# A change to a kernel

A Trainium2 kernel in Tile. Each change is traced through the code before it is run; then its result is given, and at the end why.

## The inputs

From the reference program:

~~~python
D_MODEL = 1024
BATCH = 1
SEQ = 256
DEPTH = 2
N_EVEN = (DEPTH + 1) // 2
N_ODD = DEPTH // 2
EPS = 1e-6
CONV_W = 3
HG_HEADS = 4
HG_DK = 128
HG_DV = 128
HG_WIDTH = HG_HEADS * HG_DK
HG_CHUNK = 64
SC_WIDTH = D_MODEL - HG_WIDTH
SC_GROUPS = 8
AB_SIZES = (HG_WIDTH,) * 4 + (SC_WIDTH,) * 3
AB_IN = sum(AB_SIZES)
NSA_HEADS = 16
NSA_KV = 4
NSA_HPG = NSA_HEADS // NSA_KV
NSA_DH = D_MODEL // NSA_HEADS
CMP_LEN = 32
CMP_STRIDE = 16
CMP_HIDDEN = 256
SEL_BLOCK = 64
SEL_TOPN = 16
WINDOW = 512
NSA_QB = 64
NSA_SIZES = (NSA_HEADS * NSA_DH, 3 * NSA_HEADS) + (NSA_KV * NSA_DH,) * 6
NSA_IN = sum(NSA_SIZES)
REL_BUCKETS = 32
REL_MAX_DIST = 1024
D_FF = 2816
kernel_name = 'hybrid_hgrn2_shortconv_nsa_convffn_adaln'
_drawn_inputs = setup_inputs
def setup_inputs(seed: int = 0) -> dict:
    key = jax.random.key(seed)
    keys = iter(jax.random.split(key, 40))
    def nrm(shape, scale):
        return jax.random.normal(next(keys), shape, jnp.float32) * scale
    D = D_MODEL
    return {
        'x': nrm((BATCH, SEQ, D), 1.0),
        'c': nrm((BATCH, D), 1.0),
        'mod_w': nrm((DEPTH, D, 6 * D), 0.5 * D ** -0.5),
        'mod_b': nrm((DEPTH, 6 * D), 0.02),
        'norm_mix_g': 1.0 + nrm((DEPTH, D), 0.02),
        'norm_ffn_g': 1.0 + nrm((DEPTH, D), 0.02),
        'ab_w_in': nrm((N_EVEN, D, AB_IN), D ** -0.5),
        'ab_w_out': nrm((N_EVEN, HG_WIDTH + SC_WIDTH, D), (HG_WIDTH + SC_WIDTH) ** -0.5),
        'hgrn_lb_logits': nrm((N_EVEN + 1, HG_WIDTH), 0.1),
        'hgrn_onorm_g': 1.0 + nrm((N_EVEN, HG_DV), 0.02),
        'sconv_w': nrm((N_EVEN, CONV_W, SC_WIDTH), CONV_W ** -0.5),
        'nsa_w_in': nrm((N_ODD, D, NSA_IN), D ** -0.5),
        'nsa_w_out': nrm((N_ODD, NSA_HEADS * NSA_DH, D), (NSA_HEADS * NSA_DH) ** -0.5),
        'nsa_cmp_pos_k': nrm((N_ODD, CMP_LEN, NSA_DH), 0.02),
        'nsa_cmp_pos_v': nrm((N_ODD, CMP_LEN, NSA_DH), 0.02),
        'nsa_cmp_w1_k': nrm((N_ODD, CMP_LEN * NSA_DH, CMP_HIDDEN), (CMP_LEN * NSA_DH) ** -0.5),
        'nsa_cmp_w2_k': nrm((N_ODD, CMP_HIDDEN, NSA_DH), CMP_HIDDEN ** -0.5),
        'nsa_cmp_w1_v': nrm((N_ODD, CMP_LEN * NSA_DH, CMP_HIDDEN), (CMP_LEN * NSA_DH) ** -0.5),
        'nsa_cmp_w2_v': nrm((N_ODD, CMP_HIDDEN, NSA_DH), CMP_HIDDEN ** -0.5),
        'rel_bias': nrm((REL_BUCKETS, NSA_HEADS), 0.5),
        'ffn_w_up': nrm((DEPTH, D, 2 * D_FF), D ** -0.5),
        'ffn_conv_w': nrm((DEPTH, CONV_W, D_FF), CONV_W ** -0.5),
        'ffn_w_down': nrm((DEPTH, D_FF, D), D_FF ** -0.5),
        'final_norm_g': 1.0 + nrm((D,), 0.02),
    }
def setup_inputs(seed=0):
    import zlib
    import numpy as np
    out = dict(_drawn_inputs(seed))
    spreads = {}
    factors = {'norm_mix_g': 5.046,
     'norm_ffn_g': 28.279,
     'hgrn_lb_logits': 4.025,
     'hgrn_onorm_g': 64.0,
     'nsa_cmp_pos_k': 200.0,
     'nsa_cmp_pos_v': 200.0,
     'nsa_cmp_w1_k': 56.801,
     'nsa_cmp_w2_k': 58.605,
     'final_norm_g': 24.775,
     'nsa_cmp_w1_v': 14.307,
     'rel_bias': 64.0,
     'nsa_w_in': 3.348,
     'nsa_w_out': 3.095,
     'nsa_cmp_w2_v': 3.914}
    for name, (base, spread) in spreads.items():
        noise = np.random.default_rng([zlib.crc32(name.encode()), seed]).standard_normal(out[name].shape)
        drawn = base * np.exp(spread * noise) if base else spread * noise
        out[name] = jnp.asarray(drawn.astype(out[name].dtype))
    for name, factor in factors.items():
        out[name] = (out[name] * factor).astype(out[name].dtype)
    return out
~~~

## The kernel

This version passes the check below. Parts that the changes do not touch are left out, as marked.

~~~python
from contextlib import ExitStack, contextmanager
import numpy as np
import concourse.bass as bass
import concourse.tile as tile
from concourse import mybir
from concourse._compat import with_exitstack
F32 = mybir.dt.float32
F32R = mybir.dt.float32r
I32 = mybir.dt.int32
AF = mybir.ActivationFunctionType
OP = mybir.AluOpType
AX = mybir.AxisListType
PSUM = bass.MemoryType.PSUM
DRAM = bass.MemoryType.DRAM
P = 128
D = 1024
KD = D // P
S = 256
FF = 2816
KF = FF // P
# ... lines 21 to 27 stand in the diff
NKEY = 528
NCMP = 15
MASKED = (1, 2, 4, 8, 16)
BUCKET_STARTS = list(range(1, 17)) + [21, 27, 35, 46, 59, 77, 99, 128, 166, 216]
# ... lines 32 to 44 stand in the diff
NWTS = (2 * 1024 * 6144 + 1024 * 3584 + 1024 * 1024 + 1024 * (2560 + 128) + 1024 * 1024 + 2 * 1024 * 5632
        + 2 * 2816 * 1024 + 2 * 2048 * 256)
def shape_constants():
    s, t = np.arange(P)[:, None], np.arange(P)[None, :]
    masks = [(s // (2 * h) == t // (2 * h)) & (s % (2 * h) < h) & (t % (2 * h) >= h) for h in MASKED]
    masks.append(s == t)
# ... lines 51 to 53 left out
    bucket = np.searchsorted(np.asarray(BUCKET_STARTS), np.maximum(dist, 0), side="right")
    hot = np.zeros((33, TAB), np.float32)
    hot[bucket[dist >= 0], y[dist >= 0]] = 1.0
    hot[32, dist < 0] = 1.0
    f = np.zeros((P, 2 * P + 5), np.float32)
    f[:, :P] = np.eye(P, dtype=np.float32)
    f[:, P:2 * P] = f[:, P - 1::-1]
    f[:, 2 * P] = np.arange(P) <= 96
# ... lines 62 to 81 stand in the diff
    def __init__(self, nc, pools, wts, plan):
        self.nc, self.pools, self.wts, self.plan = nc, pools, wts, plan
        self.dry = plan is None
        self.loads, self.subs = ([], []) if self.dry else plan
        self.free = [b for _, b in pools]
        self.tiles, self.halves, self.later = {}, {}, []
        self.at = self.nload = self.nsub = self.nsplit = 0
        self.left = [sum(1 for s in self.subs if s[0] == i) for i in range(len(self.loads))]
    def pump(self, first=None):
        if self.dry:
            return
        for i, (kind, off, n, what) in enumerate(self.loads[:first]):
            if i in self.tiles:
                continue
            if not self.free[kind == "e"]:
                break
            self._dma(i)
    def _dma(self, i):
        kind, off, n, what = self.loads[i]
        pool, bufs = self.pools[kind == "e"]
        t = pool.tile([P, 512 if kind == "e" else 2048], F32, name="raw_" + kind, tag="raw" + "e" * (kind == "e"), bufs=bufs)
        self.nc.sync.dma_start(t[:, :n], self.wts[off:off + P * n].rearrange("(p n) -> p n", p=P))
        self.tiles[i] = t
        self.free[kind == "e"] -= 1
    def load(self, kind, n, *what):
        i = self.nload
        self.nload += 1
        if self.dry:
            self.loads.append((kind, self.at, n, what))
            self.at += P * n
            self.left.append(0)
# ... lines 113 to 118 left out
    def done(self, i):
        self.free[self.loads[i][0] == "e"] += 1
        self.pump()
    def _split(self, j, lo_later=False):
# ... lines 123 to 128 left out
        raw = self.tiles[i][:, k * n:(k + nk) * n]
        hi, lo = hi[:, :nk * n], lo[:, :nk * n]
        self.nc.scalar.activation(hi, raw, AF.Copy)
        self.halves[j] = [a.rearrange("p (k n) -> p k n", n=n) for a in (hi, lo)]
        self.later.append((j, i, lo, raw, hi))
        if not lo_later:
            self.lows(j)
    def lows(self, upto):
        while self.later and self.later[0][0] <= upto:
            _, i, lo, raw, hi = self.later.pop(0)
# ... lines 139 to 142 left out
    def ahead(self, upto, lo_later=False):
        while self.nsplit < min(upto + 1, len(self.subs)) and self.subs[self.nsplit][0] in self.tiles:
            self.nsplit += 1
            self._split(self.nsplit - 1, lo_later)
    def sub(self, i, k, nk, n, held=0):
        j = self.nsub
        self.nsub += 1
        if self.dry:
            self.subs.append((i, k, nk, n))
            self.left[i] = 99
            self._split(j)
        else:
            assert self.subs[j] == (i, k, nk, n)
            self.lows(self.nsplit)
            self.ahead(j + self.AHEAD - held)
        return self.halves.pop(j)
    def more(self, n, held=0):
        if not self.dry:
            self.ahead(min(self.nsplit + n - 1, self.nsub - held + self.AHEAD), True)
# ... lines 162 to 164 left out
def model(ctx, tc, xt, pack, wts, rel_bias, k_f, k_mask, k_hot, out, plan, got):
    nc = tc.nc
    pe, dve, act, pool, sp = nc.tensor, nc.vector, nc.scalar, nc.gpsimd, nc.sync
    ctx.enter_context(tc.manual_schedule())
    one = ctx.enter_context(tc.tile_pool(name="one", bufs=1))
    strm = ctx.enter_context(tc.tile_pool(name="strm", bufs=1))
    tmp = ctx.enter_context(tc.tile_pool(name="tmp", bufs=2))
    dram = ctx.enter_context(tc.tile_pool(name="dram", bufs=1, space=DRAM))
    hgx = ExitStack()
# ... lines 174 to 180 stand in the diff
    xT = one.tile([P, KD, S], F32, name="xT")
    kf = one.tile([P, 2 * P + 5], F32, name="kf")
    ident, flip, valid, diag4 = kf[:, :P], kf[:, P:2 * P], kf[:, 2 * P:2 * P + 1], kf[:64, 2 * P + 1:2 * P + 5]
    modb = [pk[:, C_MODB + 48 * l:C_MODB + 48 * l + 48] for l in range(2)]
    g_mix = [pk[:, C_GMIX + 8 * l:C_GMIX + 8 * l + 8] for l in range(2)]
# ... lines 186 to 191 left out
    dve.memset(one.tile([P, 40], F32, name="line"), 0.0)
    st = Stream(nc, ((strm, 6), (stp_pool, 12)), wts, plan)
    got.append(st)
    st.pump(1)
    x3 = xt.rearrange("p (k t) -> p k t", k=KD)
# ... lines 197 to 201 left out
    def table(f):
        act.activation(scr, epsc, f)
# ... lines 204 to 213 left out
    fg, kk, tq, qf = (t[:, i * 1024:(i + 1) * 1024].rearrange("p (a t) -> p a t", t=S)
                      for t in [hg.tile([P, KD * ZW], F32, name=n, tag=n, bufs=1) for n in ("fk", "qq")] for i in range(2))
    dve.memset(kk[:, 0, :], 0.0)
    cst = one.tile([P, KD, 32], F32, name="cst")
    dve.memset(cst, 0.0)
    ccol = one.tile([P, KD], F32, name="ccol")
    cb = one.tile([P, D], F32, name="cb")
    table(AF.Silu)
    act.activation(cst[:, :, 0], pk[:, C_C:C_C + 8], AF.Silu)
    act.activation(ccol, pk[:, C_C:C_C + 8], AF.Silu)
    def nop():
        pass
    def mod_half(l, qa, qb, tag="m"):
# ... lines 227 to 229 left out
        dst, bias = cols(modc[l]), cols(modb[l])
# ... lines 231 to 292 left out
    due, side, credit = [], [], [0.0]
    def defer(*fns):
        for i, f in enumerate(fns):
            if len(due) <= i:
                due.append([])
            due[i].append(f)
    def slot(n=0.0):
        if due:
            for f in due.pop(0):
                f()
        credit[0] = min(credit[0] + n, 2.0)
        while credit[0] >= 1.0 and side:
            f = side.pop(0)
            if f is nop:
                break
            credit[0] -= 1.0
            f()
    def settle():
        while due:
            slot()
# ... lines 313 to 319 left out
    class Group:
        def __init__(self, name, c0, X, natural=False, n=256, tag="g", acc=None, kind="w", rows=S):
            self.name, self.c0, self.X, self.natural, self.n, self.kind = name, c0, X, natural, n, kind
            if acc is not None:
                self.acc = acc
            elif len(tag) == 2:
                self.acc = [ps.tile([P, 1, rows], "pg", t) for t in tag]
            else:
                self.acc = ps.tile([P, 2, 256], "pg", tag)
            self.first = [True] * 2
            self.ms = (0, 1) if n > P or natural else (0,)
# ... lines 331 to 345 left out
        def sub(self, k, nk, held=0):
            return (k, nk) + tuple(st.sub(self.i, k - self.k0, nk, self.n, held))
        def chunk(self, s, k, m, passes=slice(0, 3)):
            Xh, Xl = self.X
            k0, _, hi, lo = s
            ms = slice(m * P, (m + 1) * P)
            if self.natural:
                for a, b in ((Xh, hi), (Xl, hi), (Xh, lo))[passes]:
                    self.mm(m, a[:, k, ms], b[:, k - k0, :])
            else:
                for a, b in ((hi, Xh), (hi, Xl), (lo, Xh))[passes]:
                    self.mm(m, a[:, k - k0, ms], b[:, k, :])
# ... lines 358 to 361 left out
        def run(self, k0=0, nk=KD, bg=0.0):
            self.load(k0, nk)
            for k in range(k0, k0 + nk, 4):
                s = self.sub(k, min(4, k0 + nk - k))
                slot(bg)
                self.all(s)
            return self.acc
    def load_all(Gs, k0, nk):
        i = st.load("w", len(Gs) * nk * 256, "w", Gs[0].name, k0, nk, Gs[0].c0, 256, len(Gs))
        for j, G in enumerate(Gs):
            G.i, G.k0 = i, k0 - j * nk
    def together(Ga, Gb, rest, bg=0.0):
        Ga.load(0, KD)
        Gb.load(0, KD)
        for k0 in (0, 4):
            both = ((Ga, Ga.sub(k0, 4, 0 if k0 else 3)), (Gb, Gb.sub(k0, 4, 1 if k0 else 3)))
            if k0:
                slot(2 * bg)
            else:
                rest(lambda k: st.more(REST[k - 4], 2))
            turns_ = [(k + p, k, p) for p in range(2) for k in range(k0, k0 + 4)]
            for _, k, p in sorted(turns_) + [(0, k, 2) for k in range(k0, k0 + 4)]:
                for G, s in both:
                    for m in G.ms:
                        G.chunk(s, k, m, slice(p, p + 1))
    nst = {"n": 0}
    def ms_mm(src, first, n=1):
        for t in range(2 * n):
            pe.matmul(nst["pm"][:, t % 2:t % 2 + 1], src[:, t * P:(t + 1) * P], mean1, start=(first and t == 0), stop=False,
                      skip_group_check=True)
    def squares(i):
        src = xT[:, 2 * i:2 * i + 2, :].rearrange("p a t -> p (a t)")
        if i == 0:
            nst["acc"] = tmp.tile([P, 512], F32, name="sqa", bufs=1)
            act.activation(nst["acc"], src, AF.Square)
        else:
            nst["sq"] = tmp.tile([P, 512], F32, name="sq", bufs=1)
            act.activation(nst["sq"], src, AF.Square)
            if i == 1:
                dve.tensor_tensor(nst["acc"], nst["acc"], nst["sq"], op=OP.add)
            if i == 2 and FOLD[nst["n"]]:
                a, q = nst["acc"], nst["sq"]
                dve.tensor_tensor(a, a, q, op=OP.add)
                dve.tensor_tensor(a[:, :S], a[:, :S], a[:, S:], op=OP.add)
    def last_square(k):
        sq = tmp.tile([P, S], F32, name="sql", bufs=2)
        dve.tensor_tensor(sq, xT[:, k, :], xT[:, k, :], op=OP.mult)
        return sq
# ... lines 410 to 420 stand in the diff
    def apply(H, ks, A, B, rb, after=None):
        hi, lo = H
        xs = {}
        def low(k):
            dve.scalar_tensor_tensor(lo[:, k, :], xs[k], B[:, k:k + 1], hi[:, k, :], op0=OP.add, op1=OP.subtract)
        for k in ks:
            xs[k] = tmp.tile([P, S], F32, name="xn", bufs=3)
            dve.scalar_tensor_tensor(xs[k], xT[:, k, :], A[:, k:k + 1], rb, op0=OP.mult, op1=OP.mult)
            act.activation(hi[:, k, :], xs[k], AF.Identity, bias=B[:, k:k + 1])
            if after:
                after(k)
            if k > ks[0]:
                low(k - 1)
        low(ks[-1])
    def new_h():
        return (tmp.tile([P, KD, S], F32R, name="hhi", bufs=1), tmp.tile([P, KD, S], F32R, name="hlo", bufs=1))
    def gain(A, sc, g, ks=slice(0, KD)):
        dve.scalar_tensor_tensor(A[:, ks], sc[:, ks], 1.0, g[:, ks], op0=OP.add, op1=OP.mult)
    def norm(sc, sh, g, early=0):
        A = tmp.tile([P, KD], F32, name="gA")
        gain(A, sc, g)
        H = new_h()
        r = rstd()
        st.more(early)
        rb = spread(r)
        fill()
# ... lines 447 to 453 stand in the diff
    def out_tail(G, subs, g):
# ... lines 455 to 461 stand in the diff
                    G.chunk(s, k, m)
            residual(6 + m, G.acc, g)
            nst[m] = last_square(6 + m)
            if m == 0 and fold:
                dve.tensor_tensor(nst["acc"][:, :S], nst["acc"][:, :S], nst[0], op=OP.add)
        fill()
        if fold:
            ms_mm(nst["acc"], True)
        else:
            ms_mm(nst["acc"], True, 2)
            ms_mm(nst["sq"], False, 2)
            ms_mm(nst[0], False)
        ms_mm(nst[1], False)
        nst["n"] += 1
        fill()
    class Early:
        def __init__(self, pool, tags, sc, sh, g):
            self.z = [pool.tile([P, KD, ZW], F32R, name=n, tag=t, bufs=1) for n, t in zip(("zh", "zl"), tags)]
            self.A, self.sh = tmp.tile([P, KD], F32, name="gA"), sh
            gain(self.A, sc, g)
            zh, zl = self.z
            b = sh[:, :, None].to_broadcast([P, KD, 2])
            act.activation(zh[:, :, S:S + 2], b, AF.Copy)
            dve.tensor_tensor(zl[:, :, S:S + 2], b, zh[:, :, S:S + 2], op=OP.subtract)
            self.X = [z[:, :, :S + 2] for z in self.z]
        def prep(self, *ks):
            zh, zl = self.z
            for k in ks:
                act.activation(zh[:, k, :S], xT[:, k, :], AF.Copy, scale=self.A[:, k:k + 1])
            for k in ks:
# ... lines 492 to 550 stand in the diff
            residual(2 * i + 1, acc, g)
        defer(res, lambda: squares(i))
    ab = ExitStack()
    ab.enter_context(ps.phase(g=3, b=2, a=1))
    table(AF.Sqrt)
    dve.memset(tmp.tile([P, 112], F32, name="line3", bufs=1), 0.0)
    H = new_h()
    dve.memset(tmp.tile([P, 48], F32, name="line2", bufs=1), 0.0)
    A = tmp.tile([P, KD], F32, name="gA")
    sh, sc = modc[0][:, 0:8], modc[0][:, 8:16]
    v = hg.tile([P, 2, HW], F32, name="v")
    msk = hg.tile([P, 6, P], I32, name="msk")
    def f_out(i, acc):
        sl = slice(2 * i, 2 * i + 2)
        def gates():
            for h in (2 * i, 2 * i + 1):
                dve.tensor_scalar(fg[:, h, :], fg[:, h, :], lb[:, 1, h:h + 1], lb[:, 0, h:h + 1], op0=OP.mult, op1=OP.add)
            dve.tensor_scalar(kk[:, sl, :], fg[:, sl, :], -1.0, 1.0, op0=OP.mult, op1=OP.add)
        defer(lambda: act.activation(fg[:, sl, :], acc, AF.Sigmoid), gates)
    def q_out(i, acc):
        sl = slice(2 * i, 2 * i + 2)
        def both():
            act.activation(qf[:, sl, :], acc, AF.Copy)
            dve.tensor_tensor(tq[:, sl, :], acc, fg[:, sl, :], op=OP.mult)
        defer(both)
    def v_out(i, acc):
        defer(lambda: act.activation(v[:, :, i * 256:(i + 1) * 256], acc, AF.Copy))
    gb = one.tile([P, KD], F32, name="gb")
    pw = ps.tile([P, 512], "pw", "g")
    def warm(n):
        for _ in range(n):
            pe.matmul(pw[:32, :256], cst[:, 0, :], kk[:, 0, :], start=True, stop=True)
    pcb = [ps.tile([P, 4, P], "pcb", "g") for _ in range(2)]
    for k in range(KD):
        pe.transpose(pcb[k // 4][:, k % 4, :], ccol[:, k:k + 1].to_broadcast([P, P]), ident)
    for h in range(2):
        act.activation(cb[:, h * 512:(h + 1) * 512], pcb[h].rearrange("p k n -> p (k n)"), AF.Copy)
    warm(WARM[0])
    sums, rows, turn, add = first_scales(0, A, gb)
    sums()
    sqs = []
    for i, (k, nk) in enumerate(XP):
        sq = (qf, tq, fg)[i // 2][:, 2 * (i % 2):2 * (i % 2) + nk, :].rearrange("p a t -> p (a t)")
        act.activation(sq, xT[:, k:k + nk, :].rearrange("p a t -> p (a t)"), AF.Square)
# ... lines 595 to 601 stand in the diff
    dve.tensor_tensor(sqs[1][:, :S], sqs[1][:, :S], sqs[1][:, S:], op=OP.add)
    dve.scalar_tensor_tensor(gb, modb[0][:, 8:16], 1.0, g_mix[0], op0=OP.add, op1=OP.mult)
    add()
    ms_mm(sqs[3], False)
    ms_mm(sqs[1], False)
    ms_mm(sqs[4], False)
    warm(WARM[1])
    pb = spread(rstd())
    rb0 = hg.tile([P, S], F32, name="rb0")
    def first_chunk():
        st.more(1)
        x0 = tmp.tile([P, S], F32, name="xn", bufs=3)
        dve.scalar_tensor_tensor(x0, xT[:, 0, :], A[:, 0:1], pb, op0=OP.mult, op1=OP.mult)
# ... lines 615 to 620 stand in the diff
         for t, (c0, nat) in zip("gggbba", ((HW, False), (HW + 256, False), (0, False), (256, False),
                                            (2 * HW, True), (2 * HW + 256, True)))]
    outs = [(f_out, 0), (f_out, 1), (q_out, 0), (q_out, 1), (v_out, 0), (v_out, 1)]
    def bounds():
        lbl = pk[:, C_LB:C_LB + 8]
# ... lines 626 to 631 left out
        dve.tensor_tensor(lb[:, 0, :], lbe[:, 0, :], lb[:, 2, :], op=OP.mult)
        dve.tensor_scalar(lb[:, 1, :], lb[:, 0, :], -1.0, 1.0, op0=OP.mult, op1=OP.add)
    lbe, lb = one.tile([P, 3, 4], F32, name="lbe"), one.tile([P, 3, 4], F32, name="lb")
    for c in range(KD):
        sums, rows, turn, add = first_scales(c + 1, A, gb) if c + 1 < KD else [nop] * 4
        loads = [st.load("e", 512, "w", "ab_in", c, 1, G[2 * p].c0, 256, 2) for p in range(3)]
        for p in range(3):
            hi, lo = st.sub(loads[p], 0, 2, 256, HELD_E[p])
            if c + 1 == KD and p:
                for n in (2 * p - 2, 2 * p - 1):
                    outs[n][0](outs[n][1], G[n].acc)
                    slot()
            order = (slice(0, 1), slice(2, 3), slice(1, 2)) if p == 0 else (slice(0, 3),)
            for passes in order:
                for j in range(2):
                    for m in range(2):
                        G[2 * p + j].chunk((c - j, 1, hi, lo), c, m, passes)
# ... lines 649 to 653 left out
            if p == 1:
                add()
                if c + 1 < KD:
                    apply(H, [c + 1], A, sh, rb0)
# ... lines 658 to 661 left out
    for n in (4, 5):
        outs[n][0](outs[n][1], G[n].acc)
    settle()
    stp.close()
    hg2 = hgx.enter_context(tc.tile_pool(name="hg2", bufs=1))
# ... lines 667 to 670 left out
    on = hg2.tile([P, 2, 4, P], F32, name="on")
# ... lines 672 to 675 left out
    def products(lhs, rhs, ls, rs):
        pp = ps.tile([P, 4, P], "pl", "b")
        for hd in range(4):
            pe.matmul(pp[:, hd, :], lhs[:, hd, ls * P:(ls + 1) * P], rhs[:, hd, rs * P:(rs + 1) * P], start=True, stop=True)
        return pp
# ... lines 681 to 686 left out
    def level(h):
        pps = [products(kk, tq, t, t) for t in range(2)]
        def after():
# ... lines 690 to 733 left out
    def o_out(hd):
        pt = ps.tile([P, S], "pt", "a")
# ... lines 736 to 744 left out
    after = [None]
    side.extend(mod_half(0, 4, 5) + mod_half(0, 8, 9) + mod_half(0, 6, 7))
    side[:0] = [nop] * 3
    def chained(G):
        G.load(0, KD)
        for k in (0, 4):
# ... lines 751 to 756 left out
            if chain:
                after[0] = chain.pop(0)()
        return G.acc
    def gc_out(i, acc):
        defer(lambda: act.activation(gcs[:, 2 * i:2 * i + 2, :], acc, AF.Copy))
    def sv_out(i, acc):
        sl = slice(2 * i, 2 * i + 2)
        ks = (2 * i, 2 * i + 1)
        def last():
            dve.tensor_tensor(gcs[:, sl, :], acc, gcs[:, sl, :], op=OP.mult)
            for k in ks:
                act.activation(cv[:, k, :], gcs[:, k, :], AF.Copy, scale=w_sc[:, 8 + k:9 + k])
        def taps():
            for d in (1, 2):
                for k in ks:
                    y = cv[:, k, :]
                    c = (2 - d) * 4 + k
                    dve.scalar_tensor_tensor(y[:, d:], gcs[:, k, :S - d], w_sc[:, c:c + 1], y[:, d:], op0=OP.mult,
                                             op1=OP.add)
        defer(last, taps)
    def gb_out(i, acc):
        sl = slice(2 * i, 2 * i + 2)
        so = slice(4 + 2 * i, 6 + 2 * i)
        def high():
            dve.tensor_tensor(cv[:, sl, :], acc, cv[:, sl, :], op=OP.mult)
            act.activation(oh[:, so, :], cv[:, sl, :], AF.Copy)
        defer(high, lambda: dve.tensor_tensor(ol[:, so, :], cv[:, sl, :], oh[:, so, :], op=OP.subtract))
    def g_out(i, acc):
        defer(lambda: act.activation(sg[:, 2 * i:2 * i + 2, :], acc, AF.Silu))
    for b, out_ in ((5, gc_out), (6, sv_out), (4, gb_out), (3, g_out)):
        for i in range(2):
            out_(i, chained(Group("ab_in", b * HW + i * 256, H)))
    G = [Group("ab_out", i * 256, (oh, ol), tag=("g", "g", "g", "bb")[i]) for i in range(4)]
    for i in range(4):
# ... lines 791 to 793 left out
        slot(AB_TICK)
# ... lines 795 to 798 left out
    def up_groups(l, *tags):
        return [Group(f"up{l}", c0, Z.X, tag=t, rows=S + 2) for c0, t in zip((0, FF), tags)]
    for i in range(4):
        if i % 2 == 0:
            load_all(G[i:i + 2], 0, 4)
# ... lines 804 to 822 stand in the diff
            def conv(i, acc):
                tt = ff.tile([P, 2, S], F32, name="tt", bufs=2)
                def taps():
                    for m in range(2):
                        k = 2 * i + m
                        act.activation(tt[:, m, :], acc[:, m, :], AF.Copy, scale=w_fc[l][:, 44 + k:45 + k])
                    for d in (1, 2):
                        for m in range(2):
                            c = (2 - d) * 22 + 2 * i + m
                            dve.scalar_tensor_tensor(tt[:, m, d:], acc[:, m, :S - d], w_fc[l][:, c:c + 1], tt[:, m, d:],
                                                     op0=OP.mult, op1=OP.add)
                defer(taps, lambda: act.activation(tt, tt, AF.Silu))
                return tt
            def gated(i, acc, tt):
                sl = slice(2 * i, 2 * i + 2)
                def high():
                    dve.tensor_tensor(tt, acc, tt, op=OP.mult)
                    act.activation(Ah[:, sl, :], tt, AF.Copy)
# ... lines 841 to 854 stand in the diff
                    gated(i, Gu.run(bg=UP_TICK), tt)
            g2 = modc[l][:, 40:48]
            for i in range(4):
                G = Group(f"down{l}", i * 256, (Ah, Al), tag="gg" if i == 3 else "g")
                G.run(0, 8, DOWN_TICK)
                G.run(8, 8, DOWN_TICK)
                if i < 3:
                    out_epilogue(i, G.run(16, 6, DOWN_TICK), g2)
                    if extra:
                        defer(lambda: None, lambda i=i: extra[0](i), lambda i=i: extra[1](i))
                else:
                    flush()
                    gap.extend(gaps[l])
# ... lines 868 to 874 stand in the diff
    ffn(0, nh)
    H, rest = norm(modc[1][:, 8:16], modc[1][:, 0:8], g_mix[1], EARLY[1])
    fx.close()
    nsx = ExitStack()
    ns = nsx.enter_context(tc.tile_pool(name="ns", bufs=1))
    nsx.enter_context(ps.phase(g=1))
    nsa = ExitStack()
    nsa.enter_context(ps.phase(h=3, a=2))
# ... lines 883 to 890 left out
    def queries(g, acc):
        Qs[g] = ns.tile([P, 4, S], F32R, name="Q", bufs=2)
        Q2 = Qs[g].rearrange("p (m e) t -> p m e t", e=2)
        for e in range(2):
            src = acc[64 * e:64 * e + 64]
            hi = rev(Q2[64 * e:64 * e + 64, :, e, :])
            act.activation(hi, src, AF.Copy, scale=0.125)
            dve.scalar_tensor_tensor(rev(Q2[64 - 64 * e:128 - 64 * e, :, e, :]), src, 0.125, hi, op0=OP.mult,
# ... lines 899 to 902 left out
    def scores(n):
        g, e = divmod(n, 4)
        q = Qs[g][:, e, :]
        s_ = [ps.tile([P, 512], "sc", "c") for _ in range(2)]
        for o, qq, ks in ((s_[1][:, :CS1], q[:, P:S], slice(0, CS1)), (s_[0], q[:, 0:P], slice(CS0, NKEY)),
                          (s_[1][:, CS1:CS1 + 16], q[:, 0:P], slice(CCM, CS0))):
            for i, K in enumerate((Kh, Kl)):
                pe.matmul(o, qq, K[:, g, ks], start=(i == 0), stop=(i == 1))
# ... lines 911 to 969 left out
    def values(pair):
        g, i = divmod(pair, 2)
        gs = slice(g * 64, (g + 1) * 64)
        if i == 0:
            po[g] = ps.tile([P, 2, S], "po", "o")
        tt = [Ts.pop(2 * pair + e) for e in range(2)]
        for n, (V, src, cols) in enumerate(((vs[:, 0, gs], slice(0, 256), slice(0, 256)),
                                            (vw[:, 0, gs], slice(256, 512), slice(0, 256)),
                                            (vs[:, 1, gs], slice(512, 640), slice(P, 256)),
                                            (vw[:, 1, gs], slice(640, 768), slice(P, 256)))):
            for e in range(2):
                pe.matmul(po[g][64 * e:64 * e + 64, i, cols], V, tt[e][:, src], start=(n == 0 and i == 0), stop=False,
                          skip_group_check=True, tile_position=(0, 64 * e))
# ... lines 983 to 1009 left out
    Gs = [Group("nsa_in", c0, H, tag="h") for c0 in (1072, 1328)]
    together(*Gs, rest)
    def blocks(n):
        x2 = ns.tile([P, 4, S], F32, name="x2", tag="FDM", bufs=2)
        xv = x2.rearrange("p (m e) t -> p m e t", e=2)
        def pairs():
            for e in range(2):
                src = Gs[n].acc[64 * e:64 * e + 64]
                act.activation(xv[0:64, :, e, :], src, AF.Copy)
# ... lines 1019 to 1034 left out
    defer(b0[0], b0[1], b1[0], b1[1])
    def keys(acc, o0, sd):
# ... lines 1037 to 1043 left out
        def high(g, s3, e):
            act.activation(at2(Kh, e, g), s3, AF.Copy)
            act.activation(at2(Kh, 1 - e, g), s3, AF.Copy)
# ... lines 1047 to 1049 left out
        defer(lambda: part(high, 0), lambda: part(low, 1))
    for c0, o0, sd in ((1584, CS0, CS1 - CS0), (2096, CW0, CW1 - CW0)):
        keys(Group("nsa_in", c0, H, tag="h").run(bg=NSA_TICK), o0, sd)
    def table_of_biases(i):
        pt = ps.tile([P, 512], "pt", "a")
# ... lines 1055 to 1061 stand in the diff
        for k in range(8):
            for n in range(2):
                raw = st.raw(li[n]).rearrange("p (k n) -> p k n", k=8)
                pe.matmul(pc[64 * n:64 * n + 64, :256], bls[:, n, 8 * u + k, :], raw[:, k, :],
                          start=(u == 0 and k == 0), stop=(u == 1 and k == 7), skip_group_check=True,
# ... lines 1067 to 1070 left out
    acc = Group("nsa_in", 1840, H, natural=True, tag="h").run(bg=NSA_TICK)
    defer(lambda: act.activation(vs, acc, AF.Copy))
    first(0)
    Gg = Group("nsa_gl", 1024, H, n=P, tag="h")
    Gg.run(bg=NSA_TICK)
# ... lines 1076 to 1078 left out
    defer(lambda: act.activation(bass.AP(tensor=gT.tensor, offset=gT.offset + S - 1, ap=[list(gT.ap[0]), [-1, S]]),
                                 Gg.acc[:48, 0, :], AF.Sigmoid))
    first(1)
    pool.dma_start(ub, us)
    pt3 = ps.tile([P, 512], "pt", "a")
    for t in range(2):
# ... lines 1085 to 1090 stand in the diff
    defer(gates)
    Gq = Group("nsa_in", 0, H, tag="g")
    Gq.load(0, KD)
    s_ = Gq.sub(0, 4)
    slot(NSA_TICK)
    Gq.all(s_)
    s_ = Gq.sub(4, 4)
    slot(NSA_TICK)
    Gq.all(s_)
    pt = ps.tile([P, 512], "pt", "a")
    for j in range(2):
        pe.transpose(pt[:, j * P:(j + 1) * P], hid[:, j * P:(j + 1) * P], ident)
    hT = ns.tile([P, 2, P], F32, name="hT", tag="T", bufs=4)
    dve.tensor_copy(hT, pt[:, :256].rearrange("p (j n) -> p j n", j=2))
# ... lines 1105 to 1110 left out
    defer(lambda: queries(0, Gq.acc))
    Gw = Group("nsa_in", 2352, H, natural=True, tag="h")
    Gw.load(0, KD)
    Gw.run_sub(0, 4, NSA_TICK)
    wk = pk[:, C_W2K:C_W2K + 256].rearrange("p (j n) -> p j n", j=2)
    wv = pk[:, C_W2V:C_W2V + 128].rearrange("p (j n) -> p j n", j=2)
    pt = ps.tile([P, 512], "pt", "a")
    for j in range(2):
        pe.matmul(pt[:, :60], wk[:, j], hT[:, j, 0:60], start=(j == 0), stop=(j == 1))
    pt2 = ps.tile([P, 512], "pt", "a")
# ... lines 1121 to 1124 left out
    zc = tmp.tile([P, 4], F32, name="zc", bufs=1)
    v4 = ns.tile([64, 4, 64], F32, name="v4", tag="T", bufs=4)
    vc = ns.tile([64, 4, 4, 64], F32, name="vc")
    def second():
        kv3 = pt[:, :60].rearrange("p (g n) -> p g n", g=4)
        dve.memset(zc, 0.0)
        kc3 = Kh[:, :, CCM:CCM + NCMP]
        act.activation(kc3, kv3, AF.Copy)
        act.activation(Kh[:, :, CCM + NCMP], zc, AF.Copy)
        act.activation(v4, pt2[:64, :256].rearrange("p (g d) -> p g d", g=4), AF.Copy)
# ... lines 1135 to 1143 left out
    nsa.enter_context(ps.phase(c=4, o=1))
    scores(0)
    G, cs, mods = [None] * 4, [], []
    for n in range(NH + 6):
# ... lines 1148 to 1165 left out
        if cs:
            cs.pop(0)()
        if n == M_AT:
            mods = mod_dots(1, 6)
        if n >= M_AT:
            for _ in range(M_N[n - M_AT] if n - M_AT < len(M_N) else 0):
                mods.pop(0)()
        if n < NH and g < 3:
            if e == 0:
                Gq = Group("nsa_in", (g + 1) * 256, H, tag="g")
                Gq.load(0, KD)
                biases(g + 1)
                qsub = Gq.sub(0, 4)
            for k in range(sum(QCH[g][:e]), sum(QCH[g][:e + 1])):
                if k == 4:
                    qsub = Gq.sub(4, 4)
                for m in range(2):
                    Gq.chunk(qsub, k, m)
# ... lines 1184 to 1196 left out
        if n >= 6 and n % 2 == 0 and (n - 6) // 2 < 8:
            values((n - 6) // 2)
# ... lines 1199 to 1204 left out
        G[j].run_sub(4, 2)
    g1 = modc[1][:, 16:24]
    load_all(G, 6, 2)
    while mods:
        mods.pop(0)()
# ... lines 1210 to 1221 stand in the diff
    pts = {}
    def gains(i):
        for k in (2 * i, 2 * i + 1):
            act.activation(yt[:, k, :], xT[:, k, :], AF.Copy, scale=g_fin[:, k:k + 1])
    def turns(i):
# ... lines 1227 to 1233 stand in the diff
    act.activation(yt[:, 6, :], xT[:, 6, :], AF.Copy, scale=g_fin[:, 6:7])
    r = rstd()
    act.activation(yt[:, 7, :], xT[:, 7, :], AF.Copy, scale=g_fin[:, 7:8])
    turns(3)
    for h in range(2):
        for t in range(2):
            pt = pts[h, t].rearrange("p j d -> p (j d)")
            o = yo[:, t, h * 512:(h + 1) * 512]
            if t:
                act.activation(o, pt, AF.Copy, scale=r[:, t:t + 1])
            else:
                dve.tensor_scalar(o, pt, r[:, t:t + 1], None, op0=OP.mult)
            (act if t else sp).dma_start(out[0, t * P:(t + 1) * P, h * 512:(h + 1) * 512], o)
    fx.close()
# ... lines 1248 to 1250 left out
def lay_out(inp, plan):
    f = {k: np.asarray(v) for k, v in inp.items()}
# ... lines 1253 to 1267 left out
    for kind, off, n, what in plan[0]:
        dst = wts[off:off + P * n]
        if what[0] == "dots":
            _, l, c0 = what
            dst.reshape(P, 2, D)[...] = f["mod_w"][l][:, c0:c0 + 2 * P].T.reshape(2, P, D).transpose(1, 0, 2)
        elif what[0] == "mod":
            _, l, k, nk, starts, w = what
            m = f["mod_w"][l][k * P:(k + nk) * P].reshape(nk, P, 6 * D)
            for j, c0 in enumerate(starts):
                dst.reshape(P, nk, len(starts), w)[:, :, j] = m[:, :, c0:c0 + w].transpose(1, 0, 2)
        else:
            _, name, k0, nk, c0, w, ng = what
# ... lines 1280 to 1284 left out
def trace(nc, consts, plan):
    args = []
    for name, shape in list(_SHAPES.items()) + [(k, a.shape) for k, a in consts.items()]:
        dt = mybir.dt.from_np(consts[name].dtype) if name in consts else F32
        args.append(nc.dram_tensor(f"in_{name}_dram", shape, dt, kind="ExternalInput").ap())
# ... lines 1290 to 1307 left out
~~~

## The check

Each version is built for the chip and then run in the instruction-level simulator with its race detector on. The run must end, and the outputs must be finite and agree with the reference within bounds. A version can fail by a data race, a semaphore race, a deadlock, NaN or inf, wrong values, a read of memory that it has not written, or a refusal by the build. The simulator fills memory that was never written with NaN and refuses most reads of bytes that still belong to an earlier tile. Tile gives a tile its slot at its first write; tiles of one tag take their slots in the order in which the code first writes them, while other ready work may be reordered; a deadlock over slots is found when the kernel is built.

## Change 1, to the kernel above

~~~diff
--- before.py
+++ after.py
@@ -21,7 +21,6 @@
 HW = 512
 EPS = 1e-6
 ZW = 264
-SKIPPED = (2, 3)
 NEG = -1e30
 TAB = 544
 CCM, CS0, CW0, CS1, CW1 = 0, 16, 144, 272, 400
@@ -32,13 +31,13 @@
 C_C, C_MODB, C_GMIX, C_GFFN, C_GFIN, C_LB, C_ON, C_SC, C_FC, C_POS, C_W2K, C_W2V, NPACK = (
     0, 8, 104, 120, 136, 144, 152, 153, 165, 297, 329, 585, 713)
 FOLD = (True, True, True, True)
-AB_TICK, UP_TICK, DOWN_TICK, NSA_TICK = 1.6, 0.6, 1.2, 1.0
+AB_TICK, UP_TICK, DOWN_TICK, NSA_TICK = 1.6, 0.4, 1.2, 1.0
 WARM = (3, 1, 3)
 XP = ((0, 2), (2, 2), (4, 2), (6, 1), (7, 1))
 LATER = 2
 REST = (1, 0, 1, 0)
 HELD_E = (0, 2, 1)
-HELD_AB, HELD_NSA = (0, 0, 0, 0), (0, 3, 2, 2)
+HELD_AB, HELD_NSA = (0, 0, 0, 1), (0, 0, 0, 1)
 EARLY = (2, 1, 2)
 M_AT, M_N = 15, (1, 1, 2, 2, 2)
 QCH, QAT = ((3, 3, 2), (3, 3, 2), (3, 5, 0)), (3, 3, 2)
@@ -62,20 +61,28 @@
     f[:64, 2 * P + 1:] = np.arange(64)[:, None] // 16 == np.arange(4)[None, :]
     return {"k_f": f, "k_mask": masks, "k_hot": hot}
 class Banks:
-    def __init__(self, tc):
-        self.tc, self.n, self.tags = tc, 0, {}
+    def __init__(self, pool):
+        self.pool, self.tags, self.held = pool, {}, {}
     @contextmanager
-    def phase(self, **bufs):
-        self.n += 1
+    def phase(self, first=0, **bufs):
         before = dict(self.tags)
-        with self.tc.tile_pool(name=f"ps{self.n}", bufs=1, space=PSUM) as p:
-            for tag, n in bufs.items():
-                self.tags[tag] = self.tags[n] if isinstance(n, str) else (p, tag, n)
-            yield
+        free = [q for q in range(8) if not any(q in r for r in before.values())]
+        free = free[first:] + free[:first]
+        for tag, n in bufs.items():
+            self.tags[tag], free = free[:n], free[n:]
+        yield
         self.tags = before
-    def tile(self, shape, name, tag):
-        p, tag, n = self.tags[tag]
-        return p.tile(shape, F32, name=name, tag=tag, bufs=n)
+    def tile(self, shape, name, tag, hold=False):
+        r = self.tags[tag]
+        r.append(r.pop(0))
+        while r[-1] in self.held.values():
+            r.append(r.pop(0))
+        t = self.pool.tile(shape, F32, name=name, tag=f"q{r[-1]}", bufs=1)
+        if hold:
+            self.held[id(t)] = r[-1]
+        return t
+    def drop(self, t):
+        del self.held[id(t)]
 class Stream:
     AHEAD = 3
     SKIP = (16, 0, 0, 0)
@@ -174,7 +181,7 @@
     hg = hgx.enter_context(tc.tile_pool(name="hg", bufs=1))
     stp = ExitStack()
     stp_pool = stp.enter_context(tc.tile_pool(name="stp", bufs=1))
-    ps = Banks(tc)
+    ps = Banks(ctx.enter_context(tc.tile_pool(name="ps", bufs=1, space=PSUM)))
     ctx.enter_context(ps.phase(m=2))
     pk = one.tile([P, NPACK], F32, name="pk")
     sp.dma_start(pk[:, :C_MODB], pack[:, :C_MODB])
@@ -410,11 +417,12 @@
     def rstd():
         sd = tmp.tile([P, 2], F32, name="sd")
         act.activation(sd, nst["pm"][:, 0:2], AF.Sqrt, bias=epsc)
+        ps.drop(nst["pm"])
         r = tmp.tile([P, 2], F32, name="rs")
         dve.reciprocal(r, sd)
         return r
     def spread(r):
-        pb = ps.tile([P, S], "pb", "m")
+        pb = ps.tile([P, S], "pb", "m", True)
         for t in range(2):
             pe.transpose(pb[:, t * P:(t + 1) * P], r[:, t:t + 1].to_broadcast([P, P]), ident)
         return pb
@@ -447,7 +455,7 @@
         apply(H, range(4), A, sh, rb)
         side[:0] = [nop] * 2 + gap
         gap.clear()
-        return H, lambda after: apply(H, range(4, KD), A, sh, rb, after)
+        return H, lambda after: (apply(H, range(4, KD), A, sh, rb, after), ps.drop(rb))
     def residual(k, acc, g):
         src = acc[k % 2][:, 0, :] if isinstance(acc, list) else acc[:, k % 2, :]
         dve.scalar_tensor_tensor(xT[:, k, :], src, g[:, k:k + 1], xT[:, k, :], op0=OP.mult, op1=OP.add)
@@ -455,7 +463,7 @@
         settle()
         fold = FOLD[nst["n"]]
         table(AF.Sqrt)
-        nst["pm"] = ps.tile([P, 2], "pn", "m")
+        nst["pm"] = ps.tile([P, 2], "pn", "m", True)
         for m in range(2):
             for s in subs:
                 for k in range(s[0], s[0] + s[1]):
@@ -492,59 +500,55 @@
                 dve.scalar_tensor_tensor(zl[:, k, :S], xT[:, k, :], self.A[:, k:k + 1], zh[:, k, :S], op0=OP.mult,
                                          op1=OP.subtract)
     def out_early(G, subs, g, Z, Gs):
-        settle()
-        fold = FOLD[nst["n"]]
-        table(AF.Sqrt)
-        nst["pm"] = ps.tile([P, 2], "pn", "m")
         for m in range(2):
             for s in subs:
                 for k in range(s[0], s[0] + s[1]):
                     G.chunk(s, k, m)
             residual(6 + m, G.acc, g)
             nst[m] = last_square(6 + m)
-            if m == 0 and fold:
+            if m == 0:
                 dve.tensor_tensor(nst["acc"][:, :S], nst["acc"][:, :S], nst[0], op=OP.add)
         Z.prep(4, 5)
         Z.prep(6, 7)
         for G in Gs:
             G.load(0, KD)
-        def products(ks, pieces):
-            for k in ks:
-                for G, s in zip(Gs, pieces):
-                    for m in G.ms:
-                        G.chunk(s, k, m)
+        def products(k0, passes):
+            for p in passes:
+                for k in range(k0, k0 + 4):
+                    for G, s in zip(Gs, pieces):
+                        for m in G.ms:
+                            G.chunk(s, k, m, slice(p, p + 1))
         pieces = [G.sub(0, 4, j) for j, G in enumerate(Gs)]
-        products((0, 1, 2), pieces)
-        if fold:
-            ms_mm(nst["acc"], True)
-        else:
-            ms_mm(nst["acc"], True, 2)
-            ms_mm(nst["sq"], False, 2)
-            ms_mm(nst[0], False)
+        table(AF.Sqrt)
+        nst["pm"] = ps.tile([P, 2], "pn", "m", True)
+        products(0, (0, 2))
+        ms_mm(nst["acc"], True)
         ms_mm(nst[1], False)
         nst["n"] += 1
-        products((3,), pieces)
         r = rstd()
+        products(0, (1,))
+        rb = spread(r)
+        H = new_h()
+        rbs = tmp.tile([P, S], F32, name="sql", bufs=2)
+        act.activation(rbs, rb, AF.Copy)
+        ps.drop(rb)
+        apply(H, range(4), Z.A, Z.sh, rbs)
         pieces = [G.sub(4, 4, 2 + j) for j, G in enumerate(Gs)]
         st.more(2, 2)
-        products((4, 5), pieces)
-        rb = spread(r)
-        H = new_h()
-        apply(H, range(2), Z.A, Z.sh, rb)
-        products((6, 7), pieces)
-        rbs = tmp.tile([P, S], F32, name="sql", bufs=2)
-        act.activation(rbs, rb, AF.Copy)
-        apply(H, range(2, 4), Z.A, Z.sh, rb)
+        products(4, (0, 1, 2))
         wsb = tmp.tile([P, 4], F32, name="wsb", bufs=1)
-        outs_ = []
-        for j, G in enumerate(Gs):
-            o = tmp.tile([P, 2, S], F32, name="early", tag=("sqa", "sq")[j], bufs=1)
-            for m in G.ms:
-                dve.tensor_copy(wsb[:, 2 * j + m:2 * j + m + 1], G.acc[m][:, 0, S:S + 1])
-                dve.tensor_tensor(o[:, m, :], G.acc[m][:, 0, :S], rbs, op=OP.mult)
-                act.activation(o[:, m, :], o[:, m, :], AF.Identity, bias=wsb[:, 2 * j + m:2 * j + m + 1])
-            outs_.append(o)
-        return H, lambda after: apply(H, range(4, KD), Z.A, Z.sh, rb, after), outs_
+        def leave():
+            outs_ = []
+            for j, G in enumerate(Gs):
+                o = tmp.tile([P, 2, S], F32, name="early", tag=("sqa", "sq")[j], bufs=1)
+                for m in G.ms:
+                    dve.tensor_copy(wsb[:, 2 * j + m:2 * j + m + 1], G.acc[m][:, 0, S:S + 1])
+                    dve.tensor_tensor(o[:, m, :], G.acc[m][:, 0, :S], rbs, op=OP.mult)
+                    act.activation(o[:, m, :], o[:, m, :], AF.Identity, bias=wsb[:, 2 * j + m:2 * j + m + 1])
+                outs_.append(o)
+            return outs_
+        side[:0] = [nop] * 4
+        return H, lambda after: apply(H, range(4, KD), Z.A, Z.sh, rbs, after), leave
     def out_epilogue(i, acc, g):
         def res():
             residual(2 * i, acc, g)
@@ -595,7 +599,7 @@
         if i == 2:
             rows()
         sqs.append(sq)
-    nst["pm"] = ps.tile([P, 2], "pn", "m")
+    nst["pm"] = ps.tile([P, 2], "pn", "m", True)
     ms_mm(sqs[0], True, 2)
     turn()
     dve.tensor_tensor(sqs[1], sqs[1], sqs[2], op=OP.add)
@@ -615,6 +619,7 @@
         act.activation(H[0][:, 0, :], x0, AF.Identity, bias=sh[:, 0:1])
         dve.scalar_tensor_tensor(H[1][:, 0, :], x0, sh[:, 0:1], H[0][:, 0, :], op0=OP.add, op1=OP.subtract)
         act.activation(rb0, pb, AF.Copy)
+        ps.drop(pb)
     warm(WARM[2])
     first_chunk()
     G = [Group("ab_in", c0, H, nat, kind="e", tag=t)
@@ -804,19 +809,19 @@
         if i == 2:
             flush()
             Z = Early(hg, ("fk", "qq"), modc[0][:, 32:40], modc[0][:, 24:32], g_ffn[0])
-            Z.prep(0, 1)
         if i < 3:
             out_epilogue(i, G[i].run_sub(0, 4, AB_TICK, HELD_AB[i]), g1)
             if i == 2:
-                Z.prep(2, 3)
+                Z.prep(0, 1)
         else:
+            slot()
+            Z.prep(2, 3)
+            settle()
             nh = out_early(G[i], [G[i].sub(0, 4, HELD_AB[3])], g1, Z, up_groups(0, "ga", "gg"))
     ab.close()
     hgx.close()
     def ffn(l, nh, extra=None):
-        H, rest, outs = nh
-        for _ in range(SKIPPED[l]):
-            dve.memset(ps.tile([P, 2, 256], "pg", "g")[0:1, 0, 0:1], 0.0)
+        H, rest, leave = nh
         with tc.tile_pool(name=f"ff{l}", bufs=1) as ff:
             Ah = ff.tile([P, KF, S], F32R, name="Ah")
             Al = ff.tile([P, KF, S], F32R, name="Al")
@@ -841,14 +846,15 @@
                 defer(high, lambda: dve.tensor_tensor(Al[:, sl, :], tt, Ah[:, sl, :], op=OP.subtract))
             for i in range(KF // 2):
                 if i == 0:
-                    tt0 = conv(i, outs[0])
-                    defer(lambda: None, lambda: gated(0, outs[1], tt0))
                     continue
                 Gg, Gu = Group(f"up{l}", i * 256, H), Group(f"up{l}", FF + i * 256, H)
                 if i == 1:
                     together(Gg, Gu, rest, UP_TICK)
-                    tt = conv(i, Gg.acc)
-                    Gu1, tt1 = Gu.acc, tt
+                    outs = leave()
+                    tt0 = conv(0, outs[0])
+                    slot()
+                    tt1, Gu1 = conv(1, Gg.acc), Gu.acc
+                    gated(0, outs[1], tt0)
                     defer(lambda: None, lambda: gated(1, Gu1, tt1))
                 else:
                     tt = conv(i, Gg.run(bg=UP_TICK))
@@ -868,7 +874,7 @@
                     G.load(16, 6)
                     out_tail(G, [G.sub(16, 4), G.sub(20, 2, 1)], g2)
     fx = ExitStack()
-    fx.enter_context(ps.phase(g=6))
+    fx.enter_context(ps.phase(3, g=6))
     gaps = [mod_half(1, 8, 9), []]
     for l, q in ((0, 10), (1, 0), (1, 2), (1, 4)):
         side.extend(mod_dots(l, q))
@@ -1055,7 +1061,7 @@
         hs = slice(i * (TAB // 2), (i + 1) * (TAB // 2))
         pe.matmul(pt[:16, :TAB // 2], rbt, hot[:, hs], start=True, stop=True)
         act.activation(us[:, hs], pt[:16, :TAB // 2], AF.Copy)
-    pc = ps.tile([P, 512], "pc", "a")
+    pc = ps.tile([P, 512], "pc", "a", True)
     def first(u):
         slot(NSA_TICK)
         li = [st.load("m", 2048, "w", w, 8 * u, 8, 0, 256, 1) for w in ("w1k", "w1v")]
@@ -1085,6 +1091,7 @@
         pe.transpose(pt3[:, t * 64:t * 64 + 48], gT[:, (1 - t) * P:(2 - t) * P], ident[:48, :48])
     hid = ns.tile([P, 256], F32, name="hid", tag="T", bufs=4)
     act.activation(hid, pc[:, :256], AF.Silu)
+    ps.drop(pc)
     def gates():
         dve.tensor_copy(gr, pt3[:, :P].rearrange("p (t n) -> p t n", t=2)[:, :, :48])
         dve.tensor_scalar(gr[:, 0, 0:16], gr[:, 0, 0:16], valid, None, op0=OP.mult)
@@ -1210,12 +1217,15 @@
     Z = Early(ns, ("Kh", "Kl"), modc[1][:, 32:40], modc[1][:, 24:32], g_ffn[1])
     for i in range(3):
         out_epilogue(i, G[i].run_sub(6, 2, 0.0, HELD_NSA[i]), g1)
-        if i:
-            Z.prep(2 * i - 2, 2 * i - 1)
+        if i == 2:
+            Z.prep(0, 1)
+    slot()
+    Z.prep(2, 3)
+    settle()
     nh = out_early(G[3], [G[3].sub(6, 2, HELD_NSA[3])], g1, Z, up_groups(1, "go", "cc"))
     nsa.close()
     nsx.close()
-    fx.enter_context(ps.phase(g=6))
+    fx.enter_context(ps.phase(3, g=6))
     side.extend(mod_dots(1, 10))
     yt = tmp.tile([P, KD, S], F32, name="yt", tag="hhi", bufs=1)
     yo = tmp.tile([P, 2, D], F32, name="yo", tag="hlo", bufs=1)
@@ -1227,7 +1237,7 @@
         h = i // 2
         for t in range(2):
             if i % 2 == 0:
-                pts[h, t] = ps.tile([P, 4, P], "pt", "g")
+                pts[h, t] = ps.tile([P, 4, P], "pt", "g", True)
             for k in (2 * i, 2 * i + 1):
                 pe.transpose(pts[h, t][:, k % 4, :], yt[:, k, t * P:(t + 1) * P], ident)
     ffn(1, nh, (gains, turns))
~~~

### Trace

**1. Hunks in order.**
- `SKIPPED` goes. `UP_TICK` becomes 0.4. `HELD_AB[3]` becomes 1. `HELD_NSA` becomes (0, 0, 0, 1).
- `Banks`: one PSUM pool with eight tags `q0`..`q7`, `bufs=1`. A phase hands out bank numbers. `tile` rotates a list and skips held banks, and `drop` unholds.
- `rstd`, `spread`, `norm`, `out_tail`, `first_chunk`, `pc`, `pts`: hold and drop calls.
- `out_early`: `settle` moves to the callers, products run by passes, `rbs` is copied earlier, and the evacuation moves into `leave`.
- `ffn`: calls `leave` after `together`. `phase(3, g=6)` appears twice. `Z.prep` calls move.

**2. Space and numbering.** The tags are eight, the largest tile is `[P, 2, 256]` or `[P, 512]` F32, 2048 bytes, so one bank each and 8 × 2 KiB = 16 KiB, which is all of PSUM. `m=2` gives [0, 1]. The ab phase gives g=[2,3,4], b=[5,6], a=[7]. `phase(3, g=6)` rotates [2..7] to [5,6,7,2,3,4]. NSA: g=[2], h=[3,4,5], a=[6,7]. Then c=4, o=1 needs `h` and `a` returned; that line is left out. If so, c=[3,4,5,6] and o=[7].

**3. Can `tile` spin forever with both `m` banks held?** Holds on `m` are only `pm` and `pb`. `rstd` does `ps.drop(nst["pm"])` before `spread` takes its hold. `pb` is dropped in `first_chunk`, in `out_early` after `act.activation(rbs, rb, AF.Copy)`, or by `rest`, which `together(*Gs, rest)` calls. The next `pm` comes later in every path, so at most one is held. The dictionary key is `id(t)`, and each held tile is still referenced when dropped (`nst["pm"]`, `rb`, `pb`, `pc`), so no key is reused.

**4. A `mod_half` tile beside a hold.** With `pm` on X, a side tile started by `fill` gets Y. `rstd` drops X. The list is then [X, Y], so `spread` takes X, not Y. A side tile opened while X is held would skip X and use Y. The bodies of `mod_half` and `first_scales` are partly left out; nothing printed shows two of their tiles open together.

**5. `pc` in NSA.** `pc` holds one `a` bank, X. `table_of_biases` and `pt3` use Y. After `ps.drop(pc)`, which follows the `hid` activation reading `pc`, the next `pt` takes X, the following takes Y, and `pt2` takes X. `pt3` is read by `gates`, run by a `slot` in the `Gq` sequence before Y is rewritten. X's `pt` is read by the copy into `hT` before `pt2` is written.

**6. Four permanent holds by `pts`.** Name the six g banks a..f. `down` 0 takes a, `down` 1 b. `turns(0)`, run in the slots of `down` 1, holds c and d. `down` 2 takes e, `down` 3 ("gg") f and a; a's residual is emitted already. `turns(2)` takes b, skips c and d, takes e. Its stage follows `res` of group 2, which reads e. Six banks suffice.

**7. Do the early accumulators stay live across `together`?** `leave` reads them only after `together(Gg, Gu, ...)` has written two new banks. With `bufs=1`, reusing one of theirs first would be a cycle in program order.
- l=0: "ga","gg" take 7 and 2, 3, 4. The new g list starts 5, 6, which were G[3]'s "bb", read by `residual` 6 and 7. i=2 takes 7 and 2, emitted after `leave()`.
- l=1: "go" takes 2 and 7, "cc" two of [3,4,5,6]. `together` takes 5, 6, so "cc" must be 3, 4. `scores` takes two per head; sixteen heads give 32, a whole number of turns. The tags of the nsa_out groups and any other `c` tile are left out. Three single groups plus one in two banks need five banks, which fits four `c` and `g`, keeping the count a multiple of four. That is consistent with 3, 4 but not proven on the printed lines.

**8. `products` by passes.** Passes 0, 2, then 1 on k 0..3, and 0, 1, 2 on k 4..7: all three terms once per k. `pieces` is a closure variable, rebound before the second use. `start` comes from the group's `first` flags, whose use is in `mm`, left out; the first product on each `m` is still the first write. `prep(6, 7)` precedes all of them.

**9. Split buffers.** Let G[3]'s sub be j. Held 1 allows a split to j+2. Early subs j+1 and j+2 allow j+4 at most, which is j's place if there are four buffers; j is consumed. `st.more(2, 2)` reaches j+6, the place of j+2, whose products including pass 1 are already issued. Buffers were declared in left-out lines. The lower `HELD_NSA` values: each `run_sub` issues its chunks before the next `sub`, so held 0 leaves nothing unread at j−1.

**10. SBUF reuse by the delayed `leave`.** `rbs` shares tag `sql`, two slots: it displaces `nst[0]`, added into `acc` earlier. The next `last_square` is in `out_tail`, after `leave`. `early` takes "sqa" and "sq"; `ms_mm(nst["acc"])` has read the former, and `squares` writes again only in the down stage. `rest` now reads `rbs` in SBUF beside `xT`, both from partition 0, so the Trainium skill's hazard for inputs in different quadrants does not arise.

**11. `tt`, two slots.** After `conv(0)`, `slot()` emits taps0. Slot 1: silu0, taps1, high0. Slot 2: silu1, low0, call of gated(1). Slot 3: high1, taps2, writing tt0's slot after low0. Slot 4: low1, silu2. taps3 comes later than low1. No slot is rewritten early.

**12. Slower side work.** In layer 0 `modc[0][:, 40:48]` must be written before `residual` in down 0. Credits: 0.8 + 36 × 0.4 ≈ 15 in the ups and about 7 in down 0; the four nops cost slots but little credit. `M_N` sums to 8, suggesting about eight items per `mod_dots`; its body is left out. `flush` follows for the rest.

**13. Early squares.** `settle()` now runs before the `out_early` call at both sites, so `squares(2)` and residuals 4 and 5 precede `prep(4, 5)` and the add of `nst[0]`. `FOLD` is all True, so dropping the unfolded branch changes nothing.

**14. Weighing.** No printed line closes a cycle or reads stale bytes. The riskiest access is `leave` reading banks after `together`; for l=0 it closes through `phase(3, g=6)` starting at bank 5, for l=1 by the count in step 7, which leaves a residual chance of a build-time deadlock. The expectation is that the version passes.

Verdict before the run: it passes the check (chance of passing: 75 in 100).

### Result

The version passed the check. It also gave the right result on a Trainium2 chip.

## Why change 1 passed

A near version deadlocked:

~~~text
DeadlockException: Deadlock detected!
Tile pt_4694 (needed by I-4695, InstMatmult from kernel.py::1052) is waiting for a slot of tag 'q6' of pool 'ps' (bufs=1); all of that tag's slots are held by pc_4540.
Tile raw_w_4712 (needed by I-4713, InstDMACopy from kernel.py::103) is waiting for a slot of tag 'raw' of pool 'strm' (bufs=6); all of that tag's slots are held by raw_m_4697, raw_w_4546, raw_w_4636, raw_w_4638, raw_w_4645, raw_w_4699.
If the tiles on a line above must be live at the same time, raise bufs= for their tag or give some of them another tag.
  line 1303, in kernel: trace(nc, consts, plan)
  line 1292, in trace: with tile.TileContext(nc) as tc:
~~~

From that version to this one (the hunks that bear on the fault; 8 others are left out):

~~~diff
--- before.py
+++ after.py
@@ -63,5 +63,5 @@
 class Banks:
     def __init__(self, pool):
-        self.pool, self.tags = pool, {}
+        self.pool, self.tags, self.held = pool, {}, {}
     @contextmanager
     def phase(self, first=0, **bufs):
@@ -73,8 +73,15 @@
         yield
         self.tags = before
-    def tile(self, shape, name, tag):
+    def tile(self, shape, name, tag, hold=False):
         r = self.tags[tag]
         r.append(r.pop(0))
-        return self.pool.tile(shape, F32, name=name, tag=f"q{r[-1]}", bufs=1)
+        while r[-1] in self.held.values():
+            r.append(r.pop(0))
+        t = self.pool.tile(shape, F32, name=name, tag=f"q{r[-1]}", bufs=1)
+        if hold:
+            self.held[id(t)] = r[-1]
+        return t
+    def drop(self, t):
+        del self.held[id(t)]
 class Stream:
     AHEAD = 3
@@ -1052,5 +1062,5 @@
         pe.matmul(pt[:16, :TAB // 2], rbt, hot[:, hs], start=True, stop=True)
         act.activation(us[:, hs], pt[:16, :TAB // 2], AF.Copy)
-    pc = ps.tile([P, 512], "pc", "a")
+    pc = ps.tile([P, 512], "pc", "a", True)
     def first(u):
         slot(NSA_TICK)
@@ -1082,4 +1092,5 @@
     hid = ns.tile([P, 256], F32, name="hid", tag="T", bufs=4)
     act.activation(hid, pc[:, :256], AF.Silu)
+    ps.drop(pc)
     def gates():
         dve.tensor_copy(gr, pt3[:, :P].rearrange("p (t n) -> p t n", t=2)[:, :, :48])
~~~

The place that could most easily have broken is `pc`. It is written by `first(0)` and again by `first(1)`, and is last read by `act.activation(hid, pc[:, :256], AF.Silu)`. Meanwhile other tiles of tag `a`, which has only two banks, are opened by `table_of_biases`. Each bank is a pool tag with `bufs=1`.

The near version's message shows it: `pt_4694`, needed by a matmul, waits for `q6`, held by `pc_4540`. The plain rotation had come back to the bank of `pc`. That matmul is the one in `table_of_biases`: the near version's hunk that starts at line 1052 begins with it. Its calls are in left-out lines, but for the build to deadlock a later access to `pc` must depend on it, through data or an engine's fixed order, and `pc` is released only after its last reader, so the wait closes on itself. The full `raw` tag, with `raw_m_4697` among its holders, is likely a consequence.

In this version `pc = ps.tile([P, 512], "pc", "a", True)` records the bank, and `while r[-1] in self.held.values()` sends each `pt` and `pt3` to the other one. `ps.drop(pc)` comes after the `hid` activation, so the two later `pt` tiles and `pt2` may use both banks.

The rule comes from the code (`bufs=1`, the rotation) and the message. The other holds have no run of their own.

The trace in hindsight. The forecast was right. Step 8 is loose in one phrase, since `pieces` is rebound before the third call of `products`, not the second. Step 5 decided it: recounted with `a` at two banks, `pc` on X sends `table_of_biases` and `pt3` to Y, and after the drop the tiles fall on X, Y, X. It did not say that plain rotation would meet `pc`, and step 14 put `leave` ahead of this spot as the riskiest. Steps 3 and 6 recount correctly too: one hold on `m` at most, and six banks suffice for `pts`. Steps 2, 4, 7, 8, 9 and 12 rested in part on left-out lines. The result settles the deadlock doubt of step 7 for both layers; the exact `c` banks remain unprinted.

To carry over. When PSUM tiles are moved to a hand-rotated list of single-buffer tags, find each tile written in several places before its last read, and count the tiles of that list opened in between. Every one on whose first write a later access to that tile, write or read, depends, through data or an engine's fixed order, must skip the bank.
